# A change to a kernel

A Trainium2 kernel in raw Bass. Each change is traced through the code before it is run; then its result is given, and at the end why.

## The inputs

From the reference program:

~~~python
D_MODEL = 1024
BATCH = 1
SEQ = 1024
DEPTH = 1
MIX_WIDTH = D_MODEL
DA_HEADS = 4
DA_QK_DIM = 64
DA_V_DIM = 2 * DA_QK_DIM
DA_WIDTH = DA_HEADS * DA_V_DIM
Q_BLOCK = 128
ML_HEADS = 4
ML_QK_DIM = 64
ML_V_DIM = 128
ML_WIDTH = ML_HEADS * ML_V_DIM
ML_CONV = 4
ML_CHUNK = 64
FORGET_BIAS_LO = 3.0
FORGET_BIAS_HI = 6.0
REL_BUCKETS = 32
REL_MAX_DIST = 128
N_EXPERTS = 32
TOP_K = 4
D_FF = D_MODEL
SWIGLU_LIMIT = 7.0
SWIGLU_ALPHA = 1.702
MOE_BLOCK = 128
NORM_EPS = 1e-5
DA_Q_COLS = DA_HEADS * 2 * DA_QK_DIM
DA_K_COLS = DA_HEADS * 2 * DA_QK_DIM
DA_V_COLS = DA_WIDTH
ML_Q_COLS = ML_HEADS * ML_QK_DIM
ML_K_COLS = ML_HEADS * ML_QK_DIM
ML_V_COLS = ML_WIDTH
ML_O_COLS = ML_WIDTH
ML_GATE_COLS = 2 * ML_HEADS
IN_COLS = DA_Q_COLS + DA_K_COLS + DA_V_COLS + ML_Q_COLS + ML_K_COLS + ML_V_COLS + ML_O_COLS + ML_GATE_COLS
kernel_name = "hymba_diffattn_mlstm_moe_block"
_drawn_inputs = setup_inputs
def setup_inputs(seed: int = 0) -> dict:
    key = jax.random.key(seed)
    ks = jax.random.split(key, 24)
    def nrm(k, shape, s):
        return s * jax.random.normal(k, shape, jnp.float32)
    forget_b = jnp.linspace(FORGET_BIAS_LO, FORGET_BIAS_HI, ML_HEADS, dtype=jnp.float32)[None] + nrm(ks[10], (DEPTH, ML_HEADS), 0.1)
    input_b = nrm(ks[11], (DEPTH, ML_HEADS), 0.1)
    return {
        "x": jax.random.normal(ks[0], (BATCH, SEQ, D_MODEL), jnp.float32),
        "norm_attn_g": 1.0 + nrm(ks[1], (DEPTH, D_MODEL), 0.02),
        "w_in": nrm(ks[2], (DEPTH, D_MODEL, IN_COLS), D_MODEL ** -0.5),
        "rel_bias_table": nrm(ks[3], (REL_BUCKETS, DA_HEADS), 0.5),
        "lambda_q1": nrm(ks[4], (DEPTH, DA_QK_DIM), 0.1),
        "lambda_k1": nrm(ks[5], (DEPTH, DA_QK_DIM), 0.1),
        "lambda_q2": nrm(ks[6], (DEPTH, DA_QK_DIM), 0.1),
        "lambda_k2": nrm(ks[7], (DEPTH, DA_QK_DIM), 0.1),
        "diff_norm_g": 1.0 + nrm(ks[8], (DEPTH, DA_WIDTH), 0.02),
        "mlstm_conv_w": nrm(ks[9], (DEPTH, ML_CONV, ML_Q_COLS + ML_K_COLS), 0.5),
        "mlstm_conv_b": nrm(ks[12], (DEPTH, ML_Q_COLS + ML_K_COLS), 0.02),
        "mlstm_gate_b": jnp.concatenate([input_b, forget_b], axis=-1),
        "mlstm_o_b": nrm(ks[13], (DEPTH, ML_WIDTH), 0.1),
        "mlstm_norm_g": 1.0 + nrm(ks[14], (DEPTH, ML_WIDTH), 0.02),
        "w_out": nrm(ks[15], (DEPTH, MIX_WIDTH, D_MODEL), MIX_WIDTH ** -0.5),
        "norm_ffn_g": 1.0 + nrm(ks[16], (DEPTH, D_MODEL), 0.02),
        "router_w": nrm(ks[17], (DEPTH, D_MODEL, N_EXPERTS), D_MODEL ** -0.5),
        "router_b": nrm(ks[18], (DEPTH, N_EXPERTS), 0.01),
        "expert_w_gu": nrm(ks[19], (DEPTH, N_EXPERTS, D_MODEL, 2 * D_FF), D_MODEL ** -0.5),
        "expert_b_gu": nrm(ks[20], (DEPTH, N_EXPERTS, 2 * D_FF), 0.01),
        "expert_w_down": nrm(ks[21], (DEPTH, N_EXPERTS, D_FF, D_MODEL), D_FF ** -0.5),
        "expert_b_down": nrm(ks[22], (DEPTH, N_EXPERTS, D_MODEL), 0.01),
        "final_norm_g": 1.0 + nrm(ks[23], (D_MODEL,), 0.02),
    }
def setup_inputs(seed=0):
    import zlib
    import numpy as np
    out = dict(_drawn_inputs(seed))
    spreads = {}
    factors = {'expert_b_gu': 8.0, 'expert_b_down': 8.0, 'final_norm_g': 2.91}
    for name, (base, spread) in spreads.items():
        noise = np.random.default_rng([zlib.crc32(name.encode()), seed]).standard_normal(out[name].shape)
        drawn = base * np.exp(spread * noise) if base else spread * noise
        out[name] = __import__('jax').numpy.asarray(drawn.astype(out[name].dtype))
    for name, factor in factors.items():
        out[name] = (out[name] * factor).astype(out[name].dtype)
    return out
~~~

## The kernel

This version passes the check below. Parts that the changes do not touch are left out, as marked.

~~~python
import math
from contextlib import ExitStack
import numpy as np
import concourse.bass as bass
from concourse import mybir
F32 = mybir.dt.float32
I32 = mybir.dt.int32
U32 = mybir.dt.uint32
ALU = mybir.AluOpType
ACT = mybir.ActivationFunctionType
AX = mybir.AxisListType.X
P = 128
SEQ = 1024
D = 1024
NT = SEQ // P
KD = D // P
HALF = 512
DAH, DQ, DV = 4, 64, 128
MLH = 4
IN_COLS = 3080
EPS = 1e-5
REL_BUCKETS, REL_MAX_DIST = 32, 128
STRIP = SEQ + P - 1
MASKED = -1e30
N_EXP, TOP_K, D_FF = 32, 4, 1024
NF = D_FF // P
LIMIT, ALPHA = 7.0, 1.702
ITEM = 256
LISTS = SEQ // P
MAX_EXTRA = 15
ITEMS = N_EXP + MAX_EXTRA
ROUNDS = SEQ // ITEM - 1
WIDTHS = list(range(64, ITEM + 1, 16))
NO_ROW = 1 << 20
V_GA, V_GF, V_GD, V_GM, V_CW, V_CB, V_OB, V_ROWS = 0, 8, 16, 20, 24, 40, 44, 48
LAM_INIT = 0.8 - 0.6 * math.exp(-0.3 * 0)
def bucket_rows():
    rel = np.arange(SEQ - 1, -1, -1)
    exact = REL_BUCKETS // 2
    large = exact + (np.log(np.maximum(rel, 1).astype(np.float32) / exact) / math.log(REL_MAX_DIST / exact)
                     * (REL_BUCKETS - exact)).astype(np.int32)
    bucket = np.where(rel < exact, rel, np.minimum(large, REL_BUCKETS - 1))
    return (np.arange(REL_BUCKETS)[:, None] == bucket[None, :]).astype(np.float32)
class Steps:
    def __init__(self, eng, sem):
        self.eng, self.sem, self.n, self.base = eng, sem, 0, 0
    def do(self, ins):
        self.n += 1
        ins.then_inc(self.sem, 1)
        self.eng.wait_ge(self.sem, self.base + self.n)
def build(nc, x, norm_attn_g, w_in, rel_bias_table, lambda_q1, lambda_k1, lambda_q2, lambda_k2,
# ... lines 52 to 60 left out
    strip_dram = nc.dram_tensor("strip_dram", [DAH, STRIP + 1], F32).ap()
    h2_dram = nc.dram_tensor("h2_dram", [SEQ, D], F32).ap()
    y_dram = nc.dram_tensor("y_dram", [SEQ * TOP_K, D], F32).ap()
    list_dram = nc.dram_tensor("list_dram", [P * N_EXP * LISTS, 1], I32).ap()
    with ExitStack() as ctx:
        def sb(name, shape, dt=F32):
            return ctx.enter_context(nc.sbuf_tensor(name, shape, dt))
        def sem(name):
            return ctx.enter_context(nc.semaphore(name))
        PS = ctx.enter_context(nc.psum_tensor("PS", [P, 8, HALF], F32))
        def bank(b):
            return PS[:, b, :]
        def banks2(b):
            return PS[:, b:b + 2, :].rearrange("p b n -> p (b n)")
        unit = [sb(f"unit{i}", [P, 4128 if i == 0 else 4096]) for i in range(6)]
        pairA, pairB = sb("pairA", [P, 8192]), sb("pairB", [P, 8192])
        unit10, unit11 = sb("unit10", [P, 4096]), sb("unit11", [P, 4096])
        scratch = sb("scratch", [P, 1024])
        def kn(t, k=KD):
            return t.rearrange("p (k n) -> p k n", k=k)
        group_w = [kn(unit[i][:, 0:4096]) for i in (2, 3, 0, 1, 4, 5)]
        x_raw = kn(pairB[:, :])
        hT = kn(pairA[:, :])
        one_hot = unit11[0:REL_BUCKETS, 0:SEQ]
        strip_row = unit11[0:DAH, SEQ:SEQ + STRIP + 1]
        gate_w = kn(unit11[:, 3600:3888])
        vec_rows = unit11[0:V_ROWS, 3888:4016]
        ml_raw = kn(unit10[:, :], 4)
        ml_qk = kn(unit[2][:, :], 4)
        ml_sig = kn(unit[3][:, :], 4)
        da_q = kn(unit11[:, :], DAH)
        da_k = kn(pairB[:, 0:4096], DAH)
        da_v = kn(pairB[:, 4096:8192])
        gate_rows = pairB[:, 4096:5120]
        row_a, row_b, row_c = (pairB[0:MLH, 5120 + 1024 * i:6144 + 1024 * i] for i in range(3))
        row_g = pairB[0:MLH, 4096:5120]
        ml_v = unit[0][:, 0:NT * MLH * (DV + 1)].rearrange("p (t h d) -> p t h d", t=NT, h=MLH)
        o_gate = kn(unit[1][:, :], 4)
        m_wide = kn(unit[3][:, :], MLH)
        ml_decay = kn(unit10[:, 0:1024], 2)
        ml_w = kn(unit10[:, 1024:2048], 2)
        ml_e = kn(unit10[:, 2048:2304], 2)
        ml_h = unit10[:, 2304:2820].rearrange("p (h d) -> p h d", h=MLH)
        ml_hr = kn(unit10[:, 2820:3332], MLH)
        ml_sq = kn(unit10[:, 3332:3844], MLH)
        above = unit10[:, 3844:3972]
        pick = kn(scratch[:, 0:512], 4)
        lam_in = kn(scratch[:, 512:768], 4)
        flip = scratch[:, 768:768 + P]
        strip = kn(unit[4][:, :], DAH)
        prob = [[u[:, 0:1024], u[:, 1024:2048]] for u in (unit[3], unit10)]
        probT = kn(unit[3][:, 2048:3072], 2)
        da_o = kn(unit10[:, 2048:2560], DAH)
        da_sq = kn(unit10[:, 2560:3072], DAH)
        mixT = kn(pairA[:, :])
        w_o = [kn(unit[5][:, :], 4), kn(unit[2][:, :], 4)]
        x1 = kn(pairB[:, :])
        h2 = kn(unit10[:, 0:2048], 2)
        h2T = [kn(unit10[:, 2048 + 1024 * i:3072 + 1024 * i]) for i in range(2)]
        x_again = kn(unit11[:, 0:2048], 2)
        b_gu_rows = unit11[0:N_EXP, 2048:4096]
        chosen = scratch[:, :].rearrange("p (t c e) -> p t c e", t=NT, c=TOP_K)
        b_down = pairA[0:N_EXP, 6144:7168]
        g_allT = kn(pairA[0:N_EXP, 7168:8192])
        n_flags = ROUNDS * N_EXP
        flag, pos, pos2, val_e, val_c, val_n = (unit10[0:1, n_flags * i:n_flags * (i + 1)] for i in range(6))
        eq = kn(unit10[0:1, 1024:1024 + MAX_EXTRA * n_flags], MAX_EXTRA)
        pick_v = kn(unit10[0:1, 2560:2560 + MAX_EXTRA * n_flags], MAX_EXTRA)
        order = kn(unit11[0:1, 2048:2048 + MAX_EXTRA * n_flags], MAX_EXTRA)
        got = unit11[0:1, 3584:3584 + 64]
# ... lines 131 to 133 left out
        y_rows = kn(pairA[:, 6144:8192], 2)
        gu_w = [unit[i][:, 0:4096].rearrange("p (h k f) -> p h k f", h=2, k=KD) for i in range(4)]
        down_w = [kn(unit[4 + c // 2][:, 2048 * (c % 2):2048 * (c % 2) + 2048]) for c in range(4)]
        yT = kn(unit10[:, 2048:4096])
        glu_t = kn(unit10[:, 0:512], 2)
        glu_s = kn(unit10[:, 512:1024], 2)
        lin_b = kn(unit10[:, 1024:1536], 2)
        lin_c = kn(unit10[:, 1536:2048], 2)
        y_in = [unit[i][:, 0:4096].rearrange("p (c d) -> p c d", c=TOP_K) for i in range(4)]
        gain_wide = unit11[:, 0:1024]
        out_sb = kn(unit11[:, 1024:4096], 3)
        ident, ones, before = sb("ident", [P, P]), sb("ones", [P, P]), sb("before", [P, P])
        vec = sb("vec", [P, V_ROWS])
        gd_scaled = sb("gd_scaled", [P, DAH])
        gate_bias = sb("gate_bias", [64, 1])
        neg_half = sb("neg_half", [P, NT])
        ssq, rstd = sb("ssq", [P, NT]), sb("rstd", [P, NT])
        table = sb("table", [REL_BUCKETS, DAH])
        lam = sb("lam", [P, 4])
        a_col, em_col = sb("a_col", [P, NT, MLH]), sb("em_col", [P, NT, MLH])
# ... lines 154 to 216 left out
        def wide(ap, n):
            return ap.unsqueeze(len(ap.shape)).broadcast_to(list(ap.shape) + [n])
        def again(ap, n):
            return ap.unsqueeze(1).broadcast_to([ap.shape[0], n, ap.shape[1]])
        QKM, Q, K, V, MV, MO, GATE = range(7)
# ... lines 222 to 226 left out
        N_OUTS = len(outs)
# ... lines 228 to 230 left out
        ml_tile_end = [max(u for u, (t, _, _) in enumerate(ml_units) if t == n) + 1 for n in range(NT)]
        da_units = [(t, h) for t in range(NT) for h in range(DAH)]
        da_groups = []
        for t, h in da_units:
            da_groups.append([list(range(j, min(j + 4, t + 1))) for j in range(0, t + 1, 4)])
        N_SMALL = 7 + 2 + 1 + 1 + 4 + 1 + 1 + 2
        block = ctx.enter_context(nc.Block())
        @block.sync
        def _(sp):
# ... lines 240 to 252 left out
            sp.dma_start(w_o[0], w_out_k[:, 0:4, :]).then_inc(w_out_in0, 16)
            sp.wait_ge(ml_h_done, len(ml_units))
            sp.dma_start(w_o[1], w_out_k[:, 4:8, :]).then_inc(w_out_in1, 16)
            def load_gu(c, e):
                for h in range(2):
                    sp.dma_start(gu_w[c][:, h], w_gu[e, h, :, :, 256 * c:256 * c + 256]).then_inc(gu_in[c], 16)
            def load_down(c, e):
                sp.dma_start(down_w[c], w_down[e, :, :, 256 * c:256 * c + 256]).then_inc(down_in[c], 16)
# ... lines 261 to 282 left out
            def item_weights(i, e):
                for c in range(4):
                    sp.wait_ge(gu_done, 8 * (i - 1) + 2 * c + 2)
                    load_gu(c, e)
                for c in range(4):
                    sp.wait_ge(yT_ps, 8 * (i - 1) + 2 * c + 3)
                    load_down(c, e)
# ... lines 290 to 309 left out
            for i in range(3):
                sp.wait_ge(out_sent[i], 16 * len(range(i, NT, 3)))
        @block.gpsimd
        def _(pool):
# ... lines 314 to 367 left out
            for t in range(NT):
                for c in range(TOP_K):
                    pool.indirect_dma_start(
                        out=list_dram, out_offset=bass.IndirectOffsetOnAxis(ap=where[:, t, c:c + 1], axis=0),
                        in_=row_id[:, t, c:c + 1], in_offset=None).then_inc(list_out, 16)
            last_x, last_y = pool.to_reg(SEQ - 1), pool.to_reg(SEQ * TOP_K - 1)
            def gather(i):
                for b in range(2):
                    pool.indirect_dma_start(
                        out=xg[:, b, :], out_offset=None, in_=h2_dram,
                        in_offset=bass.IndirectOffsetOnAxis(ap=cur_x[:, b:b + 1], axis=0),
                        bounds_check=last_x, oob_is_err=False).then_inc(xg_in, 16)
# ... lines 380 to 406 left out
        def _(pe):
# ... lines 408 to 413 left out
            def turn_x(t):
                pe.wait_ge(x_scaled, t + 1)
                if t >= 2:
                    pe.wait_ge(hT_ready, t - 1)
                for k in range(KD):
                    ins = pe.transpose(bank(4 + 2 * (t % 2) + k // 4)[:, P * (k % 4):P * (k % 4) + P],
                                       x_raw[:, t, P * k:P * k + P], ident[:, :])
                ins.then_inc(x_turned, 1)
            def project(o):
# ... lines 423 to 433 left out
                for k in range(KD):
                    if kind in (V, MV):
                        ps, lhs, rhs = bank(o % 4), hT[:, k, P * b:P * b + P], group_w[kind][:, k, :]
                    elif kind == GATE:
                        ps, lhs, rhs = bank(o % 4)[0:36, :], gate_w[:, k, :], hT[:, k, HALF * a:HALF * a + HALF]
                    else:
                        ps, lhs = bank(o % 4), group_w[kind][:, k, P * b:P * b + P]
                        rhs = hT[:, k, HALF * a:HALF * a + HALF]
# ... lines 442 to 451 left out
            pe.wait_ge(em_ready, 1)
            for n, row in enumerate((row_c, row_b)):
                for t in range(NT):
                    ins = pe.transpose(bank(4)[:, 32 * n + 4 * t:32 * n + 4 * t + 4], row[:, P * t:P * t + P],
# ... lines 456 to 472 left out
            def ml_scores(u):
                t, h, js = ml_units[u]
                pe.wait_ge(ml_w_ready, u - 1) if u >= 2 else None
                lo = 64 * (h % 2)
                for n, j in enumerate(js):
                    ins = pe.matmul(bank(u % 2)[:, P * n:P * n + P], ml_qk[lo:lo + 64, 2 + h // 2, P * j:P * j + P],
                                    ml_qk[lo:lo + 64, h // 2, P * t:P * t + P], start=True, stop=True)
                ins.then_inc(ml_s_done, 1)
            def ml_sums(u):
                t, h, js = ml_units[u]
                pe.wait_ge(ml_w_ready, u + 1)
                if h == 0 and js[0] == 0 and t >= 2:
                    pe.wait_ge(ml_h_read, t - 1)
                for n, j in enumerate(js):
                    c = (DV + 1) * (h % 2)
                    ins = pe.matmul(bank(2 + 2 * (t % 2) + h // 2)[:, c:c + DV + 1], ml_w[:, u % 2, P * n:P * n + P],
                                    ml_v[:, j, h, :], start=(j == 0), stop=(j == t))
                ins.then_inc(ml_h_done, 1)
            def ml_turn(t):
                pe.wait_ge(ml_norm_ready, t + 1)
                pe.wait_ge(ml_mixed, t) if t else None
                for h in range(MLH):
                    ins = pe.transpose(bank(7)[:, P * h:P * h + P], ml_hr[:, h, :], ident[:, :])
                ins.then_inc(ml_turned, 1)
            pe.wait_ge(qk_done, 4)
            pe.wait_ge(proj_evac, N_OUTS)
            pe.wait_ge(v_ones, 1)
            ml_scores(0)
            for u in range(len(ml_units)):
                if u + 1 < len(ml_units):
                    ml_scores(u + 1)
                ml_sums(u)
                for t in range(NT - 1):
                    if u == ml_tile_end[t] + 1:
                        ml_turn(t)
            ml_turn(NT - 1)
            turned = [0]
            def da_logit(u):
                t, h = da_units[u]
                for m in range(2):
                    if u:
                        pe.wait_ge(da_max, 2 * u - 1 + m)
                    for c in range(0, t + 1, 4):
                        w = P * min(4, t + 1 - c)
                        ins = pe.matmul(bank(2 * m + c // 4)[:, 0:w], da_q[64 * m:64 * m + 64, h, P * t:P * t + P],
                                        da_k[64 * m:64 * m + 64, h, P * c:P * c + w], start=True, stop=True)
                    ins.then_inc(da_logits, 1)
            def da_values(u):
                t, h = da_units[u]
                pe.wait_ge(da_a_ready, u + 1)
                first = turned[0]
                for n, js in enumerate(da_groups[u]):
                    g = first + n
                    if g >= 2:
                        pe.wait_ge(da_aT_ready, g - 1)
                    for i, j in enumerate(js):
                        ins = pe.transpose(bank(4 + g % 2)[:, P * i:P * i + P], prob[u % 2][0][:, P * j:P * j + P],
                                           ident[:, :])
                    ins.then_inc(da_aT_ps, 1)
                if h == 0 and t >= 1:
                    pe.wait_ge(da_o_read, t)
                for n, js in enumerate(da_groups[u]):
                    g = first + n
                    pe.wait_ge(da_aT_ready, g + 1)
                    for i, j in enumerate(js):
                        ins = pe.matmul(bank(6)[:, P * h:P * h + P], probT[:, g % 2, P * i:P * i + P],
                                        da_v[:, j, P * h:P * h + P], start=(j == 0), stop=(j == t))
                ins.then_inc(da_o_done, 1)
                turned[0] += len(da_groups[u])
            def da_turn(t):
                pe.wait_ge(da_norm_ready, t + 1)
                pe.wait_ge(ml_mixed, NT)
                if t:
                    pe.wait_ge(da_mixed, t)
                for h in range(DAH):
                    ins = pe.transpose(bank(7)[:, P * h:P * h + P], da_o[:, h, :], ident[:, :])
                ins.then_inc(da_turned, 1)
            pe.wait_ge(ml_h_read, NT)
            da_logit(0)
            for u in range(len(da_units)):
                if u + 1 < len(da_units):
                    da_logit(u + 1)
                da_values(u)
                if u % DAH == 1 and u > DAH:
                    da_turn(u // DAH - 1)
            da_turn(NT - 1)
            def out_project(t):
                if t == 0:
                    pe.wait_ge(w_out_in0, 16)
                    pe.wait_ge(w_out_in1, 16)
                    pe.wait_ge(da_mixed, NT)
                if t >= 2:
                    pe.wait_ge(x1_ready, t - 1)
                for half in range(2):
                    for k in range(KD):
                        ins = pe.matmul(bank(2 * (t % 2) + half), mixT[:, k, P * t:P * t + P],
                                        w_o[k // 4][:, k % 4, HALF * half:HALF * half + HALF],
                                        start=(k == 0), stop=(k == KD - 1))
                ins.then_inc(out_proj_done, 1)
# ... lines 572 to 597 left out
            for t in range(NT):
                for s in range(t + 1):
                    pe.matmul(bank(7)[:, 32 * t:32 * t + 32], (before if s == t else ones)[:, :], mask[:, s, :],
                              start=(s == 0), stop=(s == t))
            for s in range(NT):
# ... lines 603 to 618 left out
            def turn_rows(i):
                pe.wait_ge(xg_in, 32 * i + 32)
                for q in range(4):
                    for k in range(2):
                        for b in range(2):
                            ins = pe.transpose(bank(2 + q)[:, 256 * k + P * b:256 * k + P * b + P],
                                               xg[:, b, P * (2 * q + k):P * (2 * q + k) + P], ident[:, :])
                    ins.then_inc(xT_ps, 1)
            def by_width(n, widths, body):
                if len(widths) == 1:
                    body(widths[0])
                    return
                mid = len(widths) // 2
                with pe.If(n <= widths[mid - 1]):
                    by_width(n, widths[:mid], body)
                with pe.Else():
                    by_width(n, widths[mid:], body)
# ... lines 636 to 647 left out
                    def gate_up(w):
                        for j in range(NF):
                            if j % 2 == 0:
                                pe.wait_ge(gu_in[j // 2], 32 * i + 32)
                            pe.wait_ge(glu_read, 8 * i + j + 1)
                            for h in range(2):
                                for k in range(KD):
                                    ins = pe.matmul(bank(j % 2)[:, 256 * h:256 * h + w],
                                                    gu_w[j // 2][:, h, k, P * (j % 2):P * (j % 2) + P],
                                                    xT[:, k, 0:w], start=(k == 0), stop=(k == KD - 1))
                            ins.then_inc(gu_done, 1)
# ... lines 659 to 671 left out
                    def item(w):
                        gate_up(w)
                        pe.wait_ge(y_evac, 4 * i + 1)
                        turn_rows(i + 1)
                        down(w)
# ... lines 677 to 686 left out
        def _(act):
# ... lines 688 to 708 left out
            for half in range(2):
                act.activation(strip_row[:, HALF * half:HALF * half + HALF], bank(1 + half)[0:DAH, :],
                               ACT.Copy).then_inc(strip_row_ready, 1)
            for o, (kind, a, b) in enumerate(outs):
                act.wait_ge(proj_done, o + 1)
# ... lines 714 to 716 left out
                if kind == QKM:
                    ins = act.activation(ml_raw[:, b, cols], bank(o % 4), ACT.Copy)
                elif kind == GATE:
                    ins = act.activation(gate_rows[0:36, cols], bank(o % 4)[0:36, :], ACT.Identity,
                                         bias=gate_bias[0:36, :])
                elif kind == Q:
                    if (a, b) == (0, 0):
                        act.wait_ge(strip_out, 16)
                    ins = act.activation(da_q[:, b, cols], bank(o % 4), ACT.Copy, scale=DQ ** -0.5)
                elif kind == K:
                    ins = act.activation(da_k[:, b, cols], bank(o % 4), ACT.Copy)
                elif kind == V:
                    if b == 0:
                        act.wait_ge(cols_ready, 2)
                        act.wait_ge(wide_ready, 8)
                    ins = act.activation(da_v[:, b, :], bank(o % 4), ACT.Copy)
                elif kind == MV:
                    ins = act.activation(ml_v[:, b, :, 0:DV], kn(bank(o % 4), MLH), ACT.Copy)
                else:
                    ins = act.activation(o_gate[:, b, cols], bank(o % 4), ACT.Sigmoid,
                                         bias=vec[:, V_OB + b:V_OB + b + 1])
# ... lines 738 to 747 left out
                if o + 1 == after_group[K]:
# ... lines 749 to 751 left out
                    for n in range(8):
                        act.wait_ge(wide_ps, n + 1)
                        act.activation(m_wide[:, n // 2, HALF * (n % 2):HALF * (n % 2) + HALF], bank(6 + n % 2),
                                       ACT.Copy).then_inc(wide_ready, 1)
            for n in range(8):
                act.wait_ge(strip_flipped, n + 1)
                act.activation(strip[:, n // 2, HALF * (n % 2):HALF * (n % 2) + HALF], bank(6 + n % 2),
                               ACT.Copy).then_inc(strip_ready, 1)
            act.wait_ge(lam_ready, 1)
            act.activation(lam[:, 2:4], lam[:, 0:2], ACT.Exp).then_inc(lam_exp, 1)
            for u, (t, h, js) in enumerate(ml_units):
                if u >= 2:
                    act.wait_ge(ml_w_ready, u - 1)
                for n, j in enumerate(js):
                    if j == t:
                        act.wait_ge(ml_e_ready, MLH * t + h + 1)
                        src, bias = ml_e[:, (MLH * t + h) % 2, :], 0.0
                        ins = act.activation(ml_decay[:, u % 2, P * n:P * n + P], src, ACT.Exp, scale=-1.0)
                    else:
                        ins = act.activation(ml_decay[:, u % 2, P * n:P * n + P], m_wide[:, h, P * t:P * t + P],
                                             ACT.Exp, bias=a_col[:, j, h:h + 1], scale=-1.0)
                ins.then_inc(ml_d_ready, 1)
            def da_exps(u):
                t, h = da_units[u]
                w = P * (t + 1)
                for m in range(2):
                    act.wait_ge(da_max, 2 * u + m + 1)
                    p = prob[u % 2][m][:, 0:w]
                    act.activation(p, p, ACT.Exp, bias=small[:, 8 + 4 * (u % 2) + m:9 + 4 * (u % 2) + m],
                                   accum_out=small[:, 10 + 4 * (u % 2) + m:11 + 4 * (u % 2) + m]).then_inc(da_exp, 1)
            g = 0
            da_exps(0)
            for u in range(len(da_units)):
                if u + 1 < len(da_units):
                    da_exps(u + 1)
                for js in da_groups[u]:
                    act.wait_ge(da_aT_ps, g + 1)
                    w = P * len(js)
                    act.activation(probT[:, g % 2, 0:w], bank(4 + g % 2)[:, 0:w], ACT.Copy).then_inc(da_aT_ready, 1)
                    g += 1
            for t in range(NT):
                act.wait_ge(top_ready, t + 1)
                act.activation(gate[:, t, :], top8[:, 0:TOP_K], ACT.Exp, bias=small[:, 16:17],
                               accum_out=small[:, 17:18]).then_inc(gate_exp, 1)
            act.sem_inc(yT_evac, 2)
            act.sem_inc(y_evac, 1)
            act.sem_inc(lin_read, 2)
            act.sem_inc(y_sent, 1)
            act.wait_ge(items_ready, 1)
            last = act.value_load(n_items[0:1, 0:1], min_val=N_EXP, max_val=ITEMS)
            with act.Fori(0, ITEMS) as i:
                with act.If(i < last):
                    act.wait_ge(cur_b_ready, i + 1)
# ... lines 805 to 813 left out
                    for m in range(KD):
                        act.wait_ge(yT_ps, 8 * i + m + 2)
                        act.activation(yT[:, m, :], bank(6 + m % 2)[:, 0:ITEM], ACT.Copy).then_inc(yT_evac, 1)
                    act.wait_ge(y_sent, i + 1)
                    for q in range(4):
                        act.wait_ge(y_ps, 4 * i + q + 2)
                        act.activation(y_rows[:, q // 2, HALF * (q % 2):HALF * (q % 2) + HALF], bank(2 + q),
                                       ACT.Copy).then_inc(y_evac, 1)
        @block.vector
        def _(dve):
            step = Steps(dve, dve_step)
            junk = unit11[:, 2560:3584]
            def square_sum(t, src):
                step.do(dve.tensor_tensor_reduce(junk, src[:, t, :], src[:, t, :],
                                                 1.0, 0.0, ALU.mult, ALU.add, ssq[:, t:t + 1]))
                dve.tensor_scalar(ssq[:, t:t + 1], ssq[:, t:t + 1], 1.0 / D, EPS, ALU.mult, ALU.add).then_inc(mean_sq, 1)
            dve.wait_ge(x_in[0], 16)
            square_sum(0, x_raw)
            for t in range(NT):
# ... lines 833 to 835 left out
                dve.wait_ge(rstd_ready, t + 1)
                dve.tensor_scalar(x_raw[:, t, :], x_raw[:, t, :], rstd[:, t:t + 1], None, ALU.mult).then_inc(x_scaled, 1)
                if t == 0:
                    dve.wait_ge(vec_ps, 1)
# ... lines 840 to 848 left out
            for n in range(2):
                step.do(dve.tensor_tensor_reduce(lam_in[:, 2 * n, :], lam_in[:, 2 * n, :], lam_in[:, 2 * n + 1, :], 1.0, 0.0,
                                                 ALU.mult, ALU.add, lam[:, n:n + 1]))
            dve.tensor_scalar(gd_scaled[:, :], vec[:, V_GD:V_GD + 4], 1.0 - LAM_INIT, None,
                              ALU.mult).then_inc(lam_ready, 1)
            dve.wait_ge(log_f_part, 1)
            step.do(dve.tensor_scalar(row_b, gate_rows[32:36, :], 0.0, None, ALU.min))
            step.do(dve.tensor_tensor(row_b, row_b, row_a, ALU.subtract))
            def running(src, dst, op):
                s = 1
                while s < SEQ:
                    dve.tensor_tensor(dst[:, s:], src[:, s:], src[:, :SEQ - s], op)
                    step.do(dve.tensor_copy(dst[:, 0:s], src[:, 0:s]))
                    src, dst = dst, src
                    s *= 2
            running(row_b, row_a, ALU.add)
            step.do(dve.tensor_tensor(row_c, row_g, row_b, ALU.subtract))
            step.do(dve.tensor_scalar(row_a, row_c, 0.0, None, ALU.max))
            running(row_a, row_g, ALU.max)
            dve.tensor_tensor(row_b, row_b, row_a, ALU.add).then_inc(em_in, 1)
            dve.wait_ge(proj_evac, after_group[GATE])
            for m in range(4):
                def tap(n):
                    return vec[:, V_CW + 4 * n + m:V_CW + 4 * n + m + 1]
                step.do(dve.tensor_scalar(ml_qk[:, m, :], ml_raw[:, m, :], tap(3), vec[:, V_CB + m:V_CB + m + 1],
                                          ALU.mult, ALU.add))
                for s in range(1, 4):
                    ins = dve.scalar_tensor_tensor(out=ml_qk[:, m, s:], in0=ml_raw[:, m, :SEQ - s], scalar=tap(3 - s),
                                                   in1=ml_qk[:, m, s:], op0=ALU.mult, op1=ALU.add)
                    if s < 3:
                        step.do(ins)
                    else:
                        ins.then_inc(conv_done, 1)
            for m in range(4):
                dve.wait_ge(sig_done, m + 1)
                dve.scalar_tensor_tensor(out=ml_qk[:, m, :], in0=ml_qk[:, m, :], scalar=1.0 if m < 2 else DQ ** -0.5,
                                         in1=ml_sig[:, m, :], op0=ALU.mult, op1=ALU.mult).then_inc(qk_done, 1)
            dve.wait_ge(cols_ps, 1)
            dve.tensor_copy(a_col[:, :, :], kn(bank(4)[:, 0:32])).then_inc(cols_ready, 1)
            dve.tensor_copy(em_col[:, :, :], kn(bank(4)[:, 32:64])).then_inc(cols_ready, 1)
            dve.wait_ge(proj_evac, N_OUTS)
            dve.memset(ml_v[:, :, :, DV:DV + 1], 1.0).then_inc(v_ones, 1)
            step.do(dve.tensor_tensor(o_gate, o_gate, wide(vec[:, V_GM:V_GM + 4], SEQ), ALU.mult))
            dve.wait_ge(lam_exp, 1)
            step.do(dve.tensor_tensor(lam[:, 0:1], lam[:, 3:4], lam[:, 2:3], ALU.subtract))
            step.do(dve.tensor_scalar(lam[:, 1:2], lam[:, 0:1], -LAM_INIT, None, ALU.add))
            def head_mean_square(src, sq):
                step.do(dve.tensor_tensor(sq, src, src, ALU.mult))
                step.do(dve.tensor_reduce(small[:, 0:4], sq, AX, ALU.add))
                dve.tensor_scalar(small[:, 0:4], small[:, 0:4], 1.0 / DV, EPS, ALU.mult, ALU.add).then_inc(mean_sq, 1)
            def ml_finish(t):
                dve.wait_ge(ml_h_done, ml_tile_end[t])
                for b in range(2):
                    ins = dve.tensor_copy(ml_h[:, 2 * b:2 * b + 2, :],
                                          bank(2 + 2 * (t % 2) + b)[:, 0:2 * (DV + 1)].rearrange("p (h d) -> p h d", h=2))
                ins.then_inc(ml_h_read, 1)
                dve.wait_ge(ml_h_read, t + 1)
                step.do(dve.scalar_tensor_tensor(out=small[:, 20:24], in0=ml_h[:, :, DV], scalar=-1.0,
                                                 in1=ml_h[:, :, DV], op0=ALU.mult, op1=ALU.max))
                step.do(dve.tensor_tensor(small[:, 20:24], small[:, 20:24], em_col[:, t, :], ALU.max))
                step.do(dve.reciprocal(small[:, 24:28], small[:, 20:24]))
                dve.wait_ge(ml_turned, t) if t else None
                step.do(dve.tensor_tensor(ml_hr, ml_h[:, :, 0:DV], wide(small[:, 24:28], DV), ALU.mult))
                head_mean_square(ml_hr, ml_sq)
                dve.wait_ge(rstd_ready, NT + t + 1)
                dve.tensor_tensor(ml_hr, ml_hr, wide(small[:, 4:8], DV), ALU.mult).then_inc(ml_norm_ready, 1)
            def ml_mix(t):
                dve.wait_ge(ml_turned, t + 1)
                dve.tensor_tensor(mixT[:, 4:8, P * t:P * t + P], kn(bank(7), 4), o_gate[:, :, P * t:P * t + P],
                                  ALU.mult).then_inc(ml_mixed, 1)
            for u, (t, h, js) in enumerate(ml_units):
                if js[-1] == t:
                    dve.wait_ge(consts, 8)
                    n = MLH * t + h
                    if n >= 2:
                        dve.wait_ge(ml_d_ready, u - 1)
                    dve.scalar_tensor_tensor(out=ml_e[:, n % 2, :], in0=m_wide[:, h, P * t:P * t + P],
                                             scalar=a_col[:, t, h:h + 1], in1=above, op0=ALU.subtract,
                                             op1=ALU.max).then_inc(ml_e_ready, 1)
                dve.wait_ge(ml_s_done, u + 1)
                dve.wait_ge(ml_d_ready, u + 1)
                if u >= 2:
                    dve.wait_ge(ml_h_done, u - 1)
                w = P * len(js)
                dve.tensor_tensor(ml_w[:, u % 2, 0:w], bank(u % 2)[:, 0:w], ml_decay[:, u % 2, 0:w],
                                  ALU.mult).then_inc(ml_w_ready, 1)
                for n in range(NT - 1):
                    if u == ml_tile_end[n]:
                        ml_finish(n)
                    if u == ml_tile_end[n] + 2:
                        ml_mix(n)
            ml_finish(NT - 1)
            ml_mix(NT - 1)
            def da_softmax_in(u):
                t, h = da_units[u]
                w = P * (t + 1)
                s = 8 + 4 * (u % 2)
                if u == 0:
                    dve.wait_ge(strip_ready, 8)
                if u >= 2:
                    dve.wait_ge(da_aT_ps, sum(len(x) for x in da_groups[:u - 1]))
                for m in range(2):
                    dve.wait_ge(da_logits, 2 * u + m + 1)
                    step.do(dve.tensor_tensor_reduce(prob[u % 2][m][:, 0:w], banks2(2 * m)[:, 0:w],
                                                     strip[:, h, SEQ - w:SEQ], 1.0, 3 * MASKED, ALU.add, ALU.max,
                                                     small[:, 28 + m:29 + m]))
                    dve.tensor_scalar(small[:, s + m:s + m + 1], small[:, 28 + m:29 + m], -1.0, None,
                                      ALU.mult).then_inc(da_max, 1)
            def da_combine(u):
                t, h = da_units[u]
                w = P * (t + 1)
                s = 8 + 4 * (u % 2)
                dve.wait_ge(da_exp, 2 * u + 2)
                if u:
                    dve.wait_ge(da_a_ready, u)
                step.do(dve.reciprocal(small[:, 20:22], small[:, s + 2:s + 4]))
                step.do(dve.tensor_tensor(small[:, 22:23], small[:, 21:22], lam[:, 1:2], ALU.mult))
                p0, p1 = prob[u % 2][0][:, 0:w], prob[u % 2][1][:, 0:w]
                step.do(dve.tensor_scalar(p1, p1, small[:, 22:23], None, ALU.mult))
                dve.scalar_tensor_tensor(out=p0, in0=p0, scalar=small[:, 20:21], in1=p1, op0=ALU.mult,
                                         op1=ALU.add).then_inc(da_a_ready, 1)
            def da_finish(t):
                dve.wait_ge(da_o_done, DAH * t + DAH)
                if t:
                    dve.wait_ge(da_turned, t)
                dve.tensor_copy(da_o, kn(bank(6), DAH)).then_inc(da_o_read, 1)
                dve.wait_ge(da_o_read, t + 1)
                head_mean_square(da_o, da_sq)
                dve.wait_ge(rstd_ready, 2 * NT + t + 1)
                dve.tensor_tensor(da_o, da_o, wide(small[:, 4:8], DV), ALU.mult).then_inc(da_norm_ready, 1)
            def da_mix(t):
                dve.wait_ge(da_turned, t + 1)
                dve.tensor_tensor(mixT[:, 0:4, P * t:P * t + P], kn(bank(7), 4), wide(gd_scaled[:, :], P),
                                  ALU.mult).then_inc(da_mixed, 1)
            da_softmax_in(0)
            for u in range(len(da_units)):
                if u + 1 < len(da_units):
                    da_softmax_in(u + 1)
                da_combine(u)
                if u % DAH == 0 and u:
                    da_finish(u // DAH - 1)
                if u % DAH == 2 and u > DAH:
                    da_mix(u // DAH - 1)
            da_finish(NT - 1)
            da_mix(NT - 1)
            def residual(t):
                dve.wait_ge(out_proj_done, t + 1)
                dve.wait_ge(x_again_in[t % 2], 16 * (t // 2 + 1))
                dve.tensor_tensor(x1[:, t, :], banks2(2 * (t % 2)), x_again[:, t % 2, :], ALU.add).then_inc(x1_ready, 1)
                dve.wait_ge(x1_ready, t + 1)
                if t >= 2:
                    dve.wait_ge(h2_out[t % 2], 16 * (t // 2))
                step.do(dve.tensor_tensor_reduce(h2[:, t % 2, :], x1[:, t, :], x1[:, t, :], 1.0, 0.0, ALU.mult, ALU.add,
                                                 ssq[:, t:t + 1]))
                dve.tensor_scalar(ssq[:, t:t + 1], ssq[:, t:t + 1], 1.0 / D, EPS, ALU.mult, ALU.add).then_inc(mean_sq, 1)
                dve.wait_ge(rstd_ready, 3 * NT + t + 1)
                dve.tensor_scalar(h2[:, t % 2, :], x1[:, t, :], rstd[:, t:t + 1], None, ALU.mult).then_inc(h2_ready, 1)
                for kb in range(2):
                    dve.wait_ge(h2_turned, 2 * t + kb + 1)
                    dve.tensor_tensor(h2T[t % 2][:, 4 * kb:4 * kb + 4, :], kn(bank(4 + kb), 4),
                                      wide(vec[:, V_GF + 4 * kb:V_GF + 4 * kb + 4], P), ALU.mult).then_inc(h2T_ready, 1)
            def choose(t):
# ... lines 1011 to 1016 left out
                step.do(dve.tensor_copy(idxf[:, t, :], idx8[:, 0:TOP_K]))
                dve.tensor_scalar(small[:, 16:17], top8[:, 0:1], -1.0, None, ALU.mult).then_inc(top_ready, 1)
                for c in range(TOP_K):
                    ins = dve.tensor_scalar(chosen[:, t, c, :], lanes[:, :], idxf[:, t, c:c + 1], None, ALU.is_equal)
                step.do(ins)
                step.do(dve.tensor_reduce(mask[:, t, :], chosen[:, t, :, :].rearrange("p c e -> p e c"), AX, ALU.add))
                dve.wait_ge(gate_exp, t + 1)
                step.do(dve.reciprocal(small[:, 18:19], small[:, 17:18]))
                step.do(dve.tensor_scalar(gate[:, t, :], gate[:, t, :], small[:, 18:19], None, ALU.mult))
                step.do(dve.tensor_scalar(g_all[:, t, :], chosen[:, t, 0, :], gate[:, t, 0:1], None, ALU.mult))
                for c in range(1, TOP_K):
                    ins = dve.scalar_tensor_tensor(out=g_all[:, t, :], in0=chosen[:, t, c, :], scalar=gate[:, t, c:c + 1],
# ... lines 1029 to 1047 left out
            step.do(dve.tensor_scalar(slot_lo[:, :, :], slot_i[:, :, :], P - 1, 8, ALU.bitwise_and, ALU.logical_shift_left))
            step.do(dve.tensor_scalar(slot_i[:, :, :], slot_i[:, :, :], 7, None, ALU.logical_shift_right))
            step.do(dve.tensor_tensor(slot[:, :, :], slot_i[:, :, :], slot_lo[:, :, :], ALU.add))
            dve.scalar_tensor_tensor(out=where[:, :, :], in0=idxf[:, :, :], scalar=float(LISTS), in1=slot[:, :, :],
# ... lines 1052 to 1055 left out
            for t in range(NT):
                dve.wait_ge(down_bias_done, t + 1)
                dve.tensor_tensor(x1[:, t, :], x1[:, t, :], banks2(2 * (t % 2)), ALU.add).then_inc(x1_full, 1)
            R, N = ROUNDS, ROUNDS * N_EXP
            dve.wait_ge(item_iotas, 3)
# ... lines 1061 to 1077 left out
            for i, (val, tab) in enumerate(((val_e, item_e), (val_c, item_col), (val_n, item_n))):
# ... lines 1079 to 1081 left out
                dve.memset(tab[0:1, ITEMS:ITEMS + 1], 0)
            dve.tensor_scalar(n_items[:, :], src[:, N - 1:N], float(N_EXP), None, ALU.add).then_inc(items_ready, 1)
            dve.wait_ge(list_in, 16)
            step.do(dve.tensor_scalar(x_idx[:, :], y_idx[:, :], 2, None, ALU.logical_shift_right))
# ... lines 1086 to 1092 left out
            def take_xT(i):
                for q in range(4):
                    dve.wait_ge(xT_ps, 4 * i + q + 1)
                    dve.tensor_tensor(xT[:, 2 * q:2 * q + 2, :], kn(bank(2 + q), 2),
                                      wide(vec[:, V_GF + 2 * q:V_GF + 2 * q + 2], ITEM), ALU.mult).then_inc(xT_evac, 1)
# ... lines 1098 to 1148 left out
_INS = ['x', 'norm_attn_g', 'w_in', 'rel_bias_table', 'lambda_q1', 'lambda_k1', 'lambda_q2', 'lambda_k2',
# ... lines 1150 to 1152 left out
def kernel(**inputs):
# ... lines 1154 to 1157 left out
    for name, a in [(n, inputs[n]) for n in _INS] + [("buckets", bucket_rows())]:
        a = np.ascontiguousarray(a)
        arrays[f"in_{name}_dram"] = a
        args.append(nc.dram_tensor(f"in_{name}_dram", a.shape, mybir.dt.from_np(a.dtype), kind="ExternalInput").ap())
    args.append(nc.dram_tensor("out_0_dram", (1, SEQ, D), F32, kind="ExternalOutput").ap())
# ... lines 1163 to 1166 left out
~~~

## The check

Each version is built for the chip and then run in the instruction-level simulator with its race detector on. The run must end, and the outputs must be finite and agree with the reference within bounds. A version can fail by a data race, a semaphore race, a deadlock, NaN or inf, wrong values, a read of memory that it has not written, or a refusal by the build. The simulator fills memory that was never written with NaN and refuses most reads of bytes that still belong to an earlier tile.

## Change 1, to the kernel above

~~~diff
--- before.py
+++ after.py
@@ -109,6 +109,7 @@
         flip = scratch[:, 768:768 + P]
         strip = kn(unit[4][:, :], DAH)
         prob = [[u[:, 0:1024], u[:, 1024:2048]] for u in (unit[3], unit10)]
+        prob.append([u[:, 3072:4096] for u in (unit[3], unit10)])
         probT = kn(unit[3][:, 2048:3072], 2)
         da_o = kn(unit10[:, 2048:2560], DAH)
         da_sq = kn(unit10[:, 2560:3072], DAH)
@@ -503,12 +504,13 @@
                     ml_scores(u + 1)
                 ml_sums(u)
                 for t in range(NT - 1):
-                    if u == ml_tile_end[t] + 1:
+                    if u == ml_tile_end[t] + 2:
                         ml_turn(t)
-            ml_turn(NT - 1)
             turned = [0]
             def da_logit(u):
                 t, h = da_units[u]
+                if u == 0:
+                    pe.wait_ge(ml_h_read, NT)
                 for m in range(2):
                     if u:
                         pe.wait_ge(da_max, 2 * u - 1 + m)
@@ -526,7 +528,7 @@
                     if g >= 2:
                         pe.wait_ge(da_aT_ready, g - 1)
                     for i, j in enumerate(js):
-                        ins = pe.transpose(bank(4 + g % 2)[:, P * i:P * i + P], prob[u % 2][0][:, P * j:P * j + P],
+                        ins = pe.transpose(bank(4 + g % 2)[:, P * i:P * i + P], prob[u % 3][0][:, P * j:P * j + P],
                                            ident[:, :])
                     ins.then_inc(da_aT_ps, 1)
                 if h == 0 and t >= 1:
@@ -547,14 +549,15 @@
                 for h in range(DAH):
                     ins = pe.transpose(bank(7)[:, P * h:P * h + P], da_o[:, h, :], ident[:, :])
                 ins.then_inc(da_turned, 1)
-            pe.wait_ge(ml_h_read, NT)
             da_logit(0)
-            for u in range(len(da_units)):
-                if u + 1 < len(da_units):
-                    da_logit(u + 1)
-                da_values(u)
-                if u % DAH == 1 and u > DAH:
-                    da_turn(u // DAH - 1)
+            ml_turn(NT - 1)
+            for u in range(1, len(da_units) + 2):
+                if u < len(da_units):
+                    da_logit(u)
+                if u >= 2:
+                    da_values(u - 2)
+                    if u % DAH == 0 and u > DAH:
+                        da_turn(u // DAH - 2)
             da_turn(NT - 1)
             def out_project(t):
                 if t == 0:
@@ -776,19 +779,24 @@
                 w = P * (t + 1)
                 for m in range(2):
                     act.wait_ge(da_max, 2 * u + m + 1)
-                    p = prob[u % 2][m][:, 0:w]
+                    p = prob[u % 3][m][:, 0:w]
                     act.activation(p, p, ACT.Exp, bias=small[:, 8 + 4 * (u % 2) + m:9 + 4 * (u % 2) + m],
                                    accum_out=small[:, 10 + 4 * (u % 2) + m:11 + 4 * (u % 2) + m]).then_inc(da_exp, 1)
             g = 0
-            da_exps(0)
-            for u in range(len(da_units)):
-                if u + 1 < len(da_units):
-                    da_exps(u + 1)
-                for js in da_groups[u]:
+            for u in range(len(da_units) + 2):
+                if u < len(da_units):
+                    da_exps(u)
+                for js in (da_groups[u - 2] if u >= 2 else ()):
                     act.wait_ge(da_aT_ps, g + 1)
                     w = P * len(js)
                     act.activation(probT[:, g % 2, 0:w], bank(4 + g % 2)[:, 0:w], ACT.Copy).then_inc(da_aT_ready, 1)
                     g += 1
+                if u % DAH == 1 and u > DAH:
+                    t = u // DAH - 1
+                    act.wait_ge(da_o_done, DAH * t + DAH)
+                    if t:
+                        act.wait_ge(da_turned, t)
+                    act.activation(da_o, kn(bank(6), DAH), ACT.Copy).then_inc(da_o_read, 1)
             for t in range(NT):
                 act.wait_ge(top_ready, t + 1)
                 act.activation(gate[:, t, :], top8[:, 0:TOP_K], ACT.Exp, bias=small[:, 16:17],
@@ -896,7 +904,7 @@
                 step.do(dve.tensor_tensor(sq, src, src, ALU.mult))
                 step.do(dve.tensor_reduce(small[:, 0:4], sq, AX, ALU.add))
                 dve.tensor_scalar(small[:, 0:4], small[:, 0:4], 1.0 / DV, EPS, ALU.mult, ALU.add).then_inc(mean_sq, 1)
-            def ml_finish(t):
+            def ml_take(t):
                 dve.wait_ge(ml_h_done, ml_tile_end[t])
                 for b in range(2):
                     ins = dve.tensor_copy(ml_h[:, 2 * b:2 * b + 2, :],
@@ -907,9 +915,12 @@
                                                  in1=ml_h[:, :, DV], op0=ALU.mult, op1=ALU.max))
                 step.do(dve.tensor_tensor(small[:, 20:24], small[:, 20:24], em_col[:, t, :], ALU.max))
                 step.do(dve.reciprocal(small[:, 24:28], small[:, 20:24]))
-                dve.wait_ge(ml_turned, t) if t else None
+            def ml_divide(t):
+                if t:
+                    dve.wait_ge(ml_turned, t)
                 step.do(dve.tensor_tensor(ml_hr, ml_h[:, :, 0:DV], wide(small[:, 24:28], DV), ALU.mult))
                 head_mean_square(ml_hr, ml_sq)
+            def ml_norm(t):
                 dve.wait_ge(rstd_ready, NT + t + 1)
                 dve.tensor_tensor(ml_hr, ml_hr, wide(small[:, 4:8], DV), ALU.mult).then_inc(ml_norm_ready, 1)
             def ml_mix(t):
@@ -933,23 +944,23 @@
                 dve.tensor_tensor(ml_w[:, u % 2, 0:w], bank(u % 2)[:, 0:w], ml_decay[:, u % 2, 0:w],
                                   ALU.mult).then_inc(ml_w_ready, 1)
                 for n in range(NT - 1):
-                    if u == ml_tile_end[n]:
-                        ml_finish(n)
-                    if u == ml_tile_end[n] + 2:
-                        ml_mix(n)
-            ml_finish(NT - 1)
-            ml_mix(NT - 1)
+                    for k, part in enumerate((ml_take, ml_divide, ml_norm, None, ml_mix)):
+                        if part and u == ml_tile_end[n] + k:
+                            part(n)
+            ml_take(NT - 1)
+            ml_divide(NT - 1)
+            ml_norm(NT - 1)
             def da_softmax_in(u):
                 t, h = da_units[u]
                 w = P * (t + 1)
                 s = 8 + 4 * (u % 2)
                 if u == 0:
                     dve.wait_ge(strip_ready, 8)
-                if u >= 2:
-                    dve.wait_ge(da_aT_ps, sum(len(x) for x in da_groups[:u - 1]))
+                if u >= 3:
+                    dve.wait_ge(da_aT_ps, sum(len(x) for x in da_groups[:u - 2]))
                 for m in range(2):
                     dve.wait_ge(da_logits, 2 * u + m + 1)
-                    step.do(dve.tensor_tensor_reduce(prob[u % 2][m][:, 0:w], banks2(2 * m)[:, 0:w],
+                    step.do(dve.tensor_tensor_reduce(prob[u % 3][m][:, 0:w], banks2(2 * m)[:, 0:w],
                                                      strip[:, h, SEQ - w:SEQ], 1.0, 3 * MASKED, ALU.add, ALU.max,
                                                      small[:, 28 + m:29 + m]))
                     dve.tensor_scalar(small[:, s + m:s + m + 1], small[:, 28 + m:29 + m], -1.0, None,
@@ -963,15 +974,11 @@
                     dve.wait_ge(da_a_ready, u)
                 step.do(dve.reciprocal(small[:, 20:22], small[:, s + 2:s + 4]))
                 step.do(dve.tensor_tensor(small[:, 22:23], small[:, 21:22], lam[:, 1:2], ALU.mult))
-                p0, p1 = prob[u % 2][0][:, 0:w], prob[u % 2][1][:, 0:w]
+                p0, p1 = prob[u % 3][0][:, 0:w], prob[u % 3][1][:, 0:w]
                 step.do(dve.tensor_scalar(p1, p1, small[:, 22:23], None, ALU.mult))
                 dve.scalar_tensor_tensor(out=p0, in0=p0, scalar=small[:, 20:21], in1=p1, op0=ALU.mult,
                                          op1=ALU.add).then_inc(da_a_ready, 1)
             def da_finish(t):
-                dve.wait_ge(da_o_done, DAH * t + DAH)
-                if t:
-                    dve.wait_ge(da_turned, t)
-                dve.tensor_copy(da_o, kn(bank(6), DAH)).then_inc(da_o_read, 1)
                 dve.wait_ge(da_o_read, t + 1)
                 head_mean_square(da_o, da_sq)
                 dve.wait_ge(rstd_ready, 2 * NT + t + 1)
@@ -981,14 +988,16 @@
                 dve.tensor_tensor(mixT[:, 0:4, P * t:P * t + P], kn(bank(7), 4), wide(gd_scaled[:, :], P),
                                   ALU.mult).then_inc(da_mixed, 1)
             da_softmax_in(0)
-            for u in range(len(da_units)):
-                if u + 1 < len(da_units):
-                    da_softmax_in(u + 1)
-                da_combine(u)
-                if u % DAH == 0 and u:
+            ml_mix(NT - 1)
+            for u in range(1, len(da_units) + 1):
+                da_combine(u - 1)
+                if u < len(da_units):
+                    da_softmax_in(u)
+                if u % DAH == 2 and u > DAH:
                     da_finish(u // DAH - 1)
-                if u % DAH == 2 and u > DAH:
-                    da_mix(u // DAH - 1)
+                if u % DAH == 1 and u > 2 * DAH:
+                    da_mix(u // DAH - 2)
+            da_mix(NT - 2)
             da_finish(NT - 1)
             da_mix(NT - 1)
             def residual(t):
~~~

### Trace

1. The diff, in its order.
 - `prob.append(...)`: a third pair, `unit[3][:, 3072:4096]` and `unit10[:, 3072:4096]`.
 - PE mLSTM: `ml_turn(t)` at `ml_tile_end[t] + 2`; `ml_turn(NT - 1)` follows `da_logit(0)`; the wait on `ml_h_read` moves into `da_logit(0)`.
 - PE attention: `prob[u % 3]`; `da_values` lags by two; `da_turn` at u = 8, 12, ..., 32 and at the end.
 - ACT: `prob[u % 3]`; copies to `probT` lag by two; the bank 6 to `da_o` copy and `da_o_read` come here.
 - DVE mLSTM: `ml_finish` is split into take, divide and norm at +0, +1, +2, with mix at +4; `ml_mix(NT - 1)` follows `da_softmax_in(0)`.
 - DVE attention: `prob[u % 3]`, the `da_aT_ps` wait for u >= 3, combine before softmax, new trips for finish and mix.

2. Space inside the units. unit3 holds prob[0] at 0:2048, probT at 2048:3072, prob[2][0] at 3072:4096. unit10 holds prob[1] at 0:2048, `da_o` at 2048:2560, `da_sq` at 2560:3072, prob[2][1] at 3072:4096. Nothing overlaps, and a width is at most P*8 = 1024. No allocation grows.

3. Does prob[2][1] hit live mLSTM data? It covers `ml_hr` from 3072 to 3332, `ml_sq` and `above`. Its first write is `da_softmax_in(2)`. DVE has by then run `ml_mix(NT - 1)`, which waits `ml_turned` 8, so PE has read `ml_hr`. `above` and `ml_sq` are DVE's own operands, last used earlier in its queue, and DVE's `step.do` waits since then cover those uses. prob[2][0] covers `m_wide`, whose ACT readers are behind `ml_d_ready`, which DVE waited for before each `ml_w`. Even `da_softmax_in(0)`, which writes before that mix, touches unit3 only. `prob[1]` covers `ml_decay` and `ml_w`; `ml_take(7)` waited for all `ml_h_done`. Closed.

4. mLSTM pipeline by hand. `ml_units` is in left-out lines, but a unit's scores fit a 512-column bank, so `js` has at most 4 entries: at least 4 units per tile and at least 8 for t = 7. With `ml_tile_end[0]` = 4, DVE runs take(0) at u=4, divide at 5, norm at 6, mix at 8; then take(1) at 8. `ml_h` is read by divide(0) under `step.do` before take(1) overwrites it. PE turns tile 0 at u=6, after `ml_scores(7)` and `ml_sums(6)`; DVE needs only scores 7 and earlier sums to reach norm(0). No cycle.

5. Can divide(t) overwrite `ml_hr` too early? It waits `ml_turned` t. Tile t-1 is turned at `ml_tile_end[t-1] + 2`, ahead of divide(t) at `ml_tile_end[t] + 1`. `ml_turn(t)` waits `ml_mixed` t, and mix(t-1) falls at `ml_tile_end[t-1] + 4`, no later than `ml_tile_end[t]`. Tile 6's mix at +4 is still inside tile 7's 8 units. `small[:, 0:8]` has no other DVE user between divide and norm. The `rstd_ready` producer is in unprinted lines; the order of `mean_sq` increments stays ml 0..7, then da 0..7.

6. The seam. PE: `da_logit(0)` waits `ml_h_read` 8 and writes banks 0 and 2, whose readers (`ml_w`, take(6)) are finished. Then `ml_turn(7)` waits `ml_norm_ready` 8 and `ml_mixed` 7, both earlier in DVE's queue than `da_softmax_in(0)`. DVE's `da_softmax_in(0)` needs `strip_ready` 8, which ACT raises before its mLSTM exps, and `da_logits` 2, then `ml_mix(7)` needs `ml_turned` 8. No cycle. `da_turn` waits `ml_mixed` NT before using bank 7.

7. Reuse of the three slots. `da_softmax_in(u)` waits for the groups of `da_groups[:u - 2]`, units 0 to u-3. At u=3 that is 1, unit 0's transposes, which read prob[0][0]. PE issues `da_values(0)` at its trip 2, before `da_logit(3)`. `p1` of u-3 was last read by a combine whose `da_a_ready` a later combine waited for. ACT's exps are behind `da_max`. Closed.

8. `small` still alternates by u % 2 while `prob` is by 3. Is two enough? `da_softmax_in(u)` rewrites `small[:, s + m]` of u-2 after `da_combine(u - 1)`, which waits `da_exp` 2u, so ACT read it. ACT rewrites the sums of u-2 only after `da_max` 2u+1, after combine(u-2) on DVE. Enough: only `prob[..][0]` lives until the transpose. `small[:, 28 + m]` is rewritten after the `da_exp` 2u wait, which implies the earlier `da_max` completed.

9. ACT's copy trips: u = 5, 9, ..., 33 gives t = 0..7, and `range(34)` includes 33. At u=5 it has copied unit 3's group; PE's `da_values(3)` then reaches `da_o_done` 4. PE's `da_values(4)` at PE trip 6 waits `da_o_read` 1 before bank 6 is rewritten. So no bank 6 collision. ScalarE may read PSUM and write fp32 to SBUF, as the Trainium skill's PSUM page allows. `da_o` is first written after `ml_e` and `ml_h` are dead (ACT saw `da_max` from after them).

10. Middle trip, t=4. ACT u=21 waits `da_o_done` 20 and `da_turned` 4. PE's `da_turn(3)` is at u=20 after `da_values(18)`; it waits `da_norm_ready` 4, DVE's finish(3) at u=18, and `da_mixed` 3, mix(2) at DVE u=17. finish(3) waits `da_o_read` 4, ACT u=17, which waits `da_o_done` 16 (PE trip 17) and `da_turned` 3 (PE trip 16). Each dependency is at an earlier or equal trip in a placed order. `da_values(18)` needs ACT's copies at ACT u=20, after `da_exps(20)`, which needs `da_softmax_in(20)`: `da_logit(20)` is issued before `da_values(18)`, and its `da_aT_ps` wait covers units up to 17. No cycle.

11. Two-group units. Unit 20's second transpose group g waits `da_aT_ready` g-1, whose copies belong to unit 19 and earlier; ACT does those at u=21 before the `da_o` copy. The slot of `probT` being written by ACT was read by matmuls issued before the awaited transposes, and the Trainium skill's TensorE page says matmuls complete in program order. Closed.

12. Last trips. DVE finishes t=6 at u=30, mixes 5 at u=29, then mix(6), finish(7), mix(7). mix(6) needs `da_turned` 7, PE trip 32. finish(7) needs `da_o_read` 8, ACT u=33, with `da_o_done` 32 from PE trip 33. PE's last `da_turn(7)` waits `da_norm_ready` 8 and `da_mixed` 7. All eight tiles are finished and mixed once.

13. After attention. `h2T` in unit10 2048:4096 is written after `da_mix(7)`, when the prob[2][1] users are done. The load of `gu_w[3]` into unit3 waits in left-out lines; prob[2] is last used at unit 29, before units 30 and 31, so a wait covering the last `prob[0]` and `probT` reads covers it too. `da_o_read` now has one incrementing engine, ACT.

14. Weighing. No fault was met. The riskiest new access is prob[2][1] over `ml_hr`, closed by `dve.wait_ge(ml_turned, t + 1)` in `ml_mix(NT - 1)`. Next is ACT's read of bank 6, closed by `pe.wait_ge(da_o_read, t)`. The remainder of doubt is the unprinted SP and Pool waits. A pass is forecast.

Verdict before the run: it passes the check (chance of passing: 90 in 100).

### Result

The version passed the check.

## Why change 1 passed

A near version deadlocked:

~~~text
DeadlockException: Deadlock detected!
simulate(): machine quiescent with 41 timeline(s) still parked — deadlock:
  core 0 I-1802: parked on SemWait { wait: SyncWait { sync_type: semaphore, id: 160, ant_name: Some("da_o_read"), wait_mode: sem_ge_imm, wait_value: Some(1), wait_reg: None }, receive_overhead_ns: 12 }
  core 0 I-439: parked on SemWait { wait: SyncWait { sync_type: semaphore, id: 122, ant_name: Some("mean_sq"), wait_mode: sem_ge_imm, wait_value: Some(17), wait_reg: None }, receive_overhead_ns: 35 }
[cut]
~~~

From that version to this one (the hunks that bear on the fault; 4 others are left out):

~~~diff
--- before.py
+++ after.py
@@ -792,4 +792,10 @@
                     act.activation(probT[:, g % 2, 0:w], bank(4 + g % 2)[:, 0:w], ACT.Copy).then_inc(da_aT_ready, 1)
                     g += 1
+                if u % DAH == 1 and u > DAH:
+                    t = u // DAH - 1
+                    act.wait_ge(da_o_done, DAH * t + DAH)
+                    if t:
+                        act.wait_ge(da_turned, t)
+                    act.activation(da_o, kn(bank(6), DAH), ACT.Copy).then_inc(da_o_read, 1)
             for t in range(NT):
                 act.wait_ge(top_ready, t + 1)
@@ -970,8 +980,4 @@
                                          op1=ALU.add).then_inc(da_a_ready, 1)
             def da_finish(t):
-                dve.wait_ge(da_o_done, DAH * t + DAH)
-                if t:
-                    dve.wait_ge(da_turned, t)
-                dve.tensor_copy(da_o, kn(bank(6), DAH)).then_inc(da_o_read, 1)
                 dve.wait_ge(da_o_read, t + 1)
                 head_mean_square(da_o, da_sq)
@@ -988,5 +994,5 @@
                 if u < len(da_units):
                     da_softmax_in(u)
-                if u % DAH == 3 and u > DAH:
+                if u % DAH == 2 and u > DAH:
                     da_finish(u // DAH - 1)
                 if u % DAH == 1 and u > 2 * DAH:
~~~

The easiest place to break is bank 6. At trip 6 PE runs `da_logit(6)` and then `da_values(4)`, which stops at `pe.wait_ge(da_o_read, t)` with t = 1. PE issues `da_logit(7)` only after that.

In the near version the copy that raises `da_o_read` was on DVE inside `da_finish`, called at `u % DAH == 3`. So `da_finish(0)` ran at u = 7, behind `da_softmax_in(7)`, which waits for `da_logits` 15 and then 16, both raised by `da_logit(7)`. PE waits on DVE and DVE on PE. The message fits: I-1802 is parked on `da_o_read` 1, likely this PE wait. I-439 is parked on `mean_sq` 17, which is 8 input tiles plus 8 mLSTM tiles plus the first attention tile that never came.

In this version ACT copies at its trip 5, after `da_exps(5)` and unit 3's `probT` copy. It needs only `da_o_done` 4, from PE trip 5. Its line `act.activation(da_o, kn(bank(6), DAH), ACT.Copy).then_inc(da_o_read, 1)` therefore precedes any need for `da_logit(7)`. `da_finish(0)` is now at u = 6. Each of these two moves breaks the printed cycle by reading; neither was run alone. The deciding rule, in-order issue with blocking waits, comes from the code; the message shows the stall.

The trace in hindsight. The forecast was right. Step 9 decided it: ACT's trip 5 gives `da_o_read` 1 from `da_o_done` 4, before PE's `da_values(4)` at trip 6. Steps 10 and 12 carry the same order to t = 4 and the last tile. Step 14 ranks the `prob[2][1]` overlay over `ml_hr` first and the bank 6 handoff second, while the near version broke at the handoff. Step 4 rests on the left-out `ml_units`, step 5 on the unprinted `rstd_ready` producer, and step 13 on the unprinted weight-load wait. The pass settles these doubts for the simulator only; a chip was not run.

To carry over. When a software pipeline gains lag, list for the first tile the trip at which each engine frees a PSUM bank. Check that no wait ahead of that release needs work the other engine issues only after its own wait for the bank.
